# A change to a kernel

A Trainium2 kernel in raw Bass. Each change is traced through the code before it is run; then its result is given, and at the end why.

## The inputs

From the reference program:

~~~python
D_MODEL = 1024
BATCH = 1
SEQ = 512
DEPTH = 2
CHUNK = 64
Q_BLOCK = 128
HEAD_DIM = 64
A_HEADS = D_MODEL // HEAD_DIM
A_KV_HEADS = 4
IDX_HEADS = 8
IDX_DIM = 64
TOPK_MAX = 256
B_HEADS = D_MODEL // HEAD_DIM
D_FF = 4 * D_MODEL
ROPE_THETA = 10000.0
EPS = 1e-6
N_A = DEPTH // 2
N_B = DEPTH - N_A
A_Q = A_HEADS * HEAD_DIM
A_KV = A_KV_HEADS * HEAD_DIM
A_QI = IDX_HEADS * IDX_DIM
A_IN = A_Q + 2 * A_KV + A_QI + IDX_DIM + IDX_HEADS
A_SPLITS = [A_Q, A_Q + A_KV, A_Q + 2 * A_KV, A_Q + 2 * A_KV + A_QI, A_Q + 2 * A_KV + A_QI + IDX_DIM]
B_QK = B_HEADS * HEAD_DIM
B_KV_IN = 2 * B_QK + B_HEADS
N_MIXERS = 2
N_ATTN_LAYERS = (DEPTH + N_MIXERS - 1) // N_MIXERS
N_GMLP_LAYERS = DEPTH // N_MIXERS
N_HEADS = D_MODEL // HEAD_DIM
N_KV_HEADS = N_HEADS // 4
KV_GROUP = N_HEADS // N_KV_HEADS
Q_WIDTH = N_HEADS * HEAD_DIM
KV_WIDTH = N_KV_HEADS * HEAD_DIM
QKV_WIDTH = Q_WIDTH + 2 * KV_WIDTH
ROPE_PAIRS_AXIS = HEAD_DIM // 4
GRID_W = 64
GMLP_FFN = 6 * D_MODEL
N_MOD = 6
def setup_inputs(seed=0):
    out = dict(first_inputs(seed))
    for name, value in second_inputs(seed + 1).items():
        if name != "x":
            out[name + "_2"] = value
    return out
def setup_inputs(seed=0):
    import zlib
    import numpy as np
    out = dict(_drawn_inputs(seed))
    spreads = {}
    factors = {'g_attn_a': 3.299,
     'g_kv': 8.0,
     'g_attn_b': 8.0,
     'g_mlp': 4.682,
     'g_final': 5.289,
     'norm1_g_2': 2.997,
     'attn_q_norm_g_2': 8.0,
     'attn_k_norm_g_2': 8.0,
     'gmlp_b_in_2': 63.414,
     'gmlp_ln_g_2': 40.637,
     'gmlp_ln_b_2': 200.0,
     'gmlp_b_s_2': 43.427,
     'norm2_g_2': 8.0}
    for name, (base, spread) in spreads.items():
        noise = np.random.default_rng([zlib.crc32(name.encode()), seed]).standard_normal(out[name].shape)
        drawn = base * np.exp(spread * noise) if base else spread * noise
        out[name] = __import__('jax').numpy.asarray(drawn.astype(out[name].dtype))
    for name, factor in factors.items():
        out[name] = (out[name] * factor).astype(out[name].dtype)
    return out
~~~

## The kernel

This version passes the check below. Parts that the changes do not touch are left out, as marked.

~~~python
from contextlib import ExitStack
import numpy as np
import concourse.bass as bass
from concourse import mybir
ALU = mybir.AluOpType
ACT_F = mybir.ActivationFunctionType
F32 = mybir.dt.float32
F32R = mybir.dt.float32r
P = 128
S = 512
D = 1024
NT = S // P
KC = D // P
UC = 256
EPS = 1e-6
BIG = 1e30
USED = -3e38
SHUT = -1e38
STAGE = 99
class Engine:
    def __init__(self, sem):
        self.sem, self.count, self.seen, self.eng = sem, 0, {}, None
    def wait(self, waits):
        for sem, value in flat(waits):
            if self.seen.get(sem.name, 0) < value:
                self.seen[sem.name] = value
                self.eng.wait_ge(sem, value)
    def __call__(self, issue, *waits, inc=True):
        self.wait(waits)
        done = issue(self.eng)
        if not inc:
            return None
        done.then_inc(self.sem, 1)
        self.count += 1
        return (self.sem, self.count)
    def last(self):
        return (self.sem, self.count)
class Loader(Engine):
    def __init__(self):
        self.at, self.seen, self.eng = {}, {}, None
    def load(self, sem, issue, *waits):
        self.wait(waits)
        issue(self.eng).then_inc(sem, 16)
        self.at[sem.name] = self.at.get(sem.name, 0) + 16
        return (sem, self.at[sem.name])
def flat(waits):
    for w in waits:
        if w is None:
            continue
        if isinstance(w, tuple) and len(w) == 2 and isinstance(w[1], int):
            yield w
        else:
            yield from flat(w)
class Buf:
    def __init__(self, ap, free=()):
        self.ap, self.ready, self.free = ap, [], list(free)
class Split:
    def __init__(self, hi, lo, free=()):
        self.hi, self.lo = hi, lo
        self.ready = [[] for _ in range(KC)]
        self.free = list(free)
def program(nc, t, consts, out):
    with ExitStack() as ctx:
        PE, ACT, DVE, POOL = (Engine(ctx.enter_context(nc.semaphore(n))) for n in ("pe", "act", "dve", "pool"))
        SP, ACTQ = Loader(), Loader()
        for engine, issuer in ((PE, nc.tensor), (ACT, nc.scalar), (DVE, nc.vector), (POOL, nc.gpsimd), (SP, nc.sync), (ACTQ, nc.scalar)):
            engine.eng = issuer
        body(nc, ctx, t, consts, out, PE, ACT, DVE, POOL, SP, ACTQ)
def body(nc, ctx, t, consts, out, PE, ACT, DVE, POOL, SP, ACTQ):
    def sem(name):
        return ctx.enter_context(nc.semaphore(name))
    def sb(name, shape, dt=F32, stack=ctx):
        return stack.enter_context(nc.sbuf_tensor(name, shape, dt))
    banks = [Buf(ctx.enter_context(nc.psum_tensor(f"bank{i}", [P, 512], F32))) for i in range(8)]
    HT = sb("HT", [P, KC, S])
    h_ready = [[] for _ in range(KC)]
    X = Split(sb("Xhi", [P, KC, S], F32R), sb("Xlo", [P, KC, S], F32R))
    NRAW, NSP = 2, 2
    raw = [Buf(sb(f"raw{i}", [P, KC, UC])) for i in range(NRAW)]
    raw_sem = [sem(f"raw_in{i}") for i in range(NRAW)]
    whi = [sb(f"whi{i}", [P, KC, UC], F32R) for i in range(NSP)]
    wlo = [sb(f"wlo{i}", [P, KC, UC], F32R) for i in range(NSP)]
    wfree = [[] for _ in range(NSP)]
    tmp = [Buf(sb(f"tmp{i}", [P, S])) for i in range(4)]
    held = [Buf(sb(f"held{i}", [P, S])) for i in range(3)]
    rstd = Buf(sb("rstd", [P, S]))
    rope = [None]
    ident = sb("ident", [P, P])
    ones = sb("ones", [P, P])
    mean = sb("mean", [P, P])
    head_mean = sb("head_mean", [P, P])
    perm = [sb(f"perm{i}", [P, P]) for i in range(2)]
    one_hot = sb("one_hot", [P, 16])
    eps = sb("eps", [P, 1])
    V1 = sb("V1", [P, 114])
    V2 = sb("V2", [P, 96])
    bf = sb("bf", [P, 16])
    cond = sb("cond", [P, 3, KC])
    MOD = [sb(f"MOD{i}", [P, 48]) for i in range(2)]
    GM = sb("GM", [P, 4, KC])
    acc = [Buf(sb(f"acc{i}", [P, UC])) for i in range(2)]
    stats = sb("stats", [P, 6, 4])
    stat = [Buf(stats[:, i, :]) for i in range(6)]
    bst = sb("bst", [P, NT, 6, 6])
    mv = sb("mv", [P, NT, 2])
    rsv = sb("rsv", [P, NT])
    nmr = sb("nmr", [P, NT])
    tmp_at = [0]
    def scratch():
        b = tmp[tmp_at[0] % len(tmp)]
        tmp_at[0] += 1
        return b
    held_at = [0]
    def hold():
        b = held[held_at[0] % len(held)]
        held_at[0] += 1
        return b
    later = []
    def defer(n, fn):
        later.append([n, fn])
    def tick(force=False):
        for item in later:
            item[0] -= 1
        while True:
            due = [item for item in later if force or item[0] <= 0]
            if not due:
                return
            later.remove(due[0])
            due[0][1]()
    s_const = sem("const_in")
    def const(dst, name):
        src = consts[name]
        return SP.load(s_const, lambda e, dst=dst, src=src: e.dma_start(dst, src))
    s_ident = sem("ident_in")
    i_in = SP.load(s_ident, lambda e: e.dma_start(ident[:], consts["ident"]))
    DVE(lambda e: e.memset(mean[:], 1.0 / D))
    DVE(lambda e: e.memset(ones[:], 1.0))
    d_const = DVE(lambda e: e.memset(eps[:], EPS))
    s_vec = sem("vec_in")
    def phase_end():
        return [PE.last(), ACT.last(), DVE.last(), POOL.last()]
    def block_of(w, r0, c0, n):
        return w[r0:r0 + D, c0:c0 + n].rearrange("(c p) n -> p c n", p=P)
    plan = []
    def plan_cols(name, w, c0, n, r0=0):
        for c in range(c0, c0 + n, UC):
            k = min(UC, c0 + n - c)
            plan.append((name, block_of(w, r0, c, k), k))
# ... lines 149 to 151 left out
        def up_g(g):
            plan_cols(name + "u", up, g * D, D)
        def down_g(g):
            plan_cols(name + "d", down, 0, D, r0=g * D)
# ... lines 156 to 196 left out
    def load_next():
        n = loaded[0]
        if n >= len(plan):
            return
        name, src, k = plan[n]
        k = UC if name == "ada" else k
        place = raw[n % NRAW]
        loads[n] = SP.load(raw_sem[n % NRAW], lambda e, place=place, src=src, k=k: e.dma_start(place.ap[:, :, 0:k], src), place.free)
        place.free = []
        loaded[0] += 1
    gemm_no = [0]
    def split_next():
        while split_at[0] < len(plan):
            n = split_at[0]
            split_at[0] += 1
            if n >= loaded[0]:
                load_next()
            name, _, k = plan[n]
            place = raw[n % NRAW]
            if name == "ada":
                ada_unit(place, loads[n], *k)
                load_next()
                continue
            slot = gemm_no[0] % NSP
            gemm_no[0] += 1
            hi, lo = whi[slot], wlo[slot]
            ready = []
            for c0, c1 in ((0, KC // 2), (KC // 2, KC)):
                a = ACT(lambda e: e.activation(hi[:, c0:c1, 0:k], place.ap[:, c0:c1, 0:k], ACT_F.Copy), loads[n], wfree[slot])
                p = POOL(lambda e: e.tensor_tensor(
                    lo[:, c0:c1, 0:k], place.ap[:, c0:c1, 0:k], hi[:, c0:c1, 0:k].bitcast(F32), ALU.subtract), a, wfree[slot])
                ready += [[a, p]] * (KC // 2)
            place.free = [p]
            splits[n] = (name, slot, ready)
            load_next()
            return
    def ada_unit(place, arrived, layer, col):
# ... lines 234 to 238 left out
        place.free = [tok]
        a.ready = [tok]
        def sums():
            b = banks[7]
            for j in range(2):
                m = PE(lambda e, j=j: e.matmul(b.ap[:, j:j + 1], a.ap[:, j * P:(j + 1) * P], ones[:, 0:1], start=True, stop=True),
                       a.ready, b.free)
            a.free = [m]
            d = DVE(lambda e: e.tensor_tensor(MOD[layer][:, col:col + 2], b.ap[:, 0:2],
                                              V2[:, layer * 48 + col:layer * 48 + col + 2], ALU.add), m, v2_ready)
            b.free = [d]
            mod_ready[layer] = [d]
        defer(3, sums)
    current = []
    def unit(name):
        while used[0] not in splits:
            if plan[used[0]][0] == "ada" and used[0] < split_at[0]:
                used[0] += 1
                continue
            split_next()
        n = used[0]
        used[0] += 1
        got, slot, ready = splits.pop(n)
        assert got == name, (got, name)
        return slot, ready
    gb = [0]
    def gemm_bank():
        b = banks[gb[0] % 4]
        gb[0] += 1
        return b
    def gemm_fm(name, x, n_cols, evac):
        at = 0
        while at < n_cols:
            slot, ready = unit(name)
            split_next()
            k = min(UC, n_cols - at)
            for j in range(0, k, P):
                m_cols = min(P, k - j)
                b = gemm_bank()
                n = 0
                for c in range(KC):
                    for w, v in ((whi, x.hi), (whi, x.lo), (wlo, x.hi)):
                        m = PE(lambda e, w=w, v=v, c=c, j=j, n=n, b=b, m_cols=m_cols: e.matmul(
                            b.ap[0:m_cols, :], w[slot][:, c, j:j + m_cols], v[:, c, :], start=(n == 0), stop=(n == 3 * KC - 1)),
                            ready[c], b.free, x.ready[c], inc=(n == 3 * KC - 1))
                        n += 1
                x.free = [m]
                wfree[slot] = [m]
                tick()
                evac((at + j) // P, b, m)
            at += k
    def gemm_tm(name, x, n_cols, evac):
        at = 0
        while at < n_cols:
            slot, ready = unit(name)
            split_next()
            k = min(UC, n_cols - at)
            for i in range(NT):
                b = gemm_bank()
                n = 0
                for c in range(KC):
                    for v, w in ((x.hi, whi), (x.hi, wlo), (x.lo, whi)):
                        m = PE(lambda e, w=w, v=v, c=c, i=i, n=n, b=b, k=k: e.matmul(
                            b.ap[:, 0:k], v[:, c, i * P:(i + 1) * P], w[slot][:, c, 0:k], start=(n == 0), stop=(n == 3 * KC - 1)),
                            ready[c], b.free, x.ready[c], inc=(n == 3 * KC - 1))
                        n += 1
                x.free = [m]
                wfree[slot] = [m]
                tick()
                evac(i, at, k, b, m)
            at += k
    def to_split(full, ready, x, c):
        a = ACT(lambda e: e.activation(x.hi[:, c, :], full, ACT_F.Copy), ready, x.free)
        d = (POOL if c % 3 == 1 else DVE)(lambda e: e.tensor_tensor(x.lo[:, c, :], full, x.hi[:, c, :].bitcast(F32), ALU.subtract), a)
        x.ready[c] = [a, d]
        return d
    def square(c):
        b, q = banks[6], hold()
        a = ACT(lambda e: e.activation(q.ap[:], HT[:, c, :], ACT_F.Square), h_ready[c], q.free)
        def add():
            q.free = [PE(lambda e: e.matmul(b.ap[:], mean[:], q.ap[:], start=(c == 0), stop=(c == KC - 1)), a, b.free, d_const)]
        defer(1, add)
    def mean_square():
        tick(force=True)
        b, m = banks[6], PE.last()
        a = ACT(lambda e: e.activation(rstd.ap[:], b.ap[:], ACT_F.Sqrt, bias=eps[:, 0:1]), m, rstd.free)
        b.free = [a]
        d = DVE(lambda e: e.reciprocal(rstd.ap[:], rstd.ap[:]), a)
        rstd.ready = [d]
    def normed(x, gain, shift, ready):
        for c in range(KC):
            q = scratch()
            d = DVE(lambda e, q=q, c=c: e.scalar_tensor_tensor(q.ap[:], HT[:, c, :], gain[:, c:c + 1], rstd.ap[:], ALU.mult, ALU.mult),
                    rstd.ready, ready, q.free)
            if shift is not None:
                d = DVE(lambda e, q=q, c=c: e.tensor_scalar(q.ap[:], q.ap[:], shift[:, c:c + 1], None, ALU.add), d)
            rstd.free = [d]
            q.free = [to_split(q.ap[:], d, x, c)]
    def add_to_h(o, b, m, gate=None, ready=(), last=True):
        if gate is None:
            d = DVE(lambda e: e.tensor_tensor(HT[:, o, :], b.ap[:], HT[:, o, :], ALU.add), m, h_ready[o])
        else:
            d = DVE(lambda e: e.scalar_tensor_tensor(HT[:, o, :], b.ap[:], gate[:, o:o + 1], HT[:, o, :], ALU.mult, ALU.add), m, h_ready[o], ready)
        b.free = [d]
        h_ready[o] = [d]
        if last:
            square(o)
    def mlp(name, gate=None, ready=()):
        with ExitStack() as region:
            free = phase_end()
            H = [Split(sb(f"{name}Hhi{i}", [P, KC, S], F32R, region), sb(f"{name}Hlo{i}", [P, KC, S], F32R, region), free) for i in range(2)]
            def up(g):
                h = H[g % 2]
                write_after = list(h.free)
                def evac(o, b, m):
                    q, r = scratch(), scratch()
                    a = ACT(lambda e: e.activation(q.ap[:], b.ap[:], ACT_F.Relu), m, q.free)
                    b.free = [a]
                    a2 = ACT(lambda e: e.activation(h.hi[:, o, :], q.ap[:], ACT_F.Square), a, write_after)
                    d = DVE(lambda e: e.tensor_tensor(r.ap[:], q.ap[:], q.ap[:], ALU.mult), a, r.free)
                    q.free = [a2, d]
                    d = DVE(lambda e: e.tensor_tensor(h.lo[:, o, :], r.ap[:], h.hi[:, o, :].bitcast(F32), ALU.subtract), a2, d, write_after)
                    r.free = [d]
                    h.ready[o] = [a2, d]
                gemm_fm(name + "u", X, D, evac)
            def down(g):
                gemm_fm(name + "d", H[g % 2], D, lambda o, b, m: add_to_h(o, b, m, gate, ready, g == 3 and name != "m3"))
            for f, g in ((up, 0), (up, 1), (down, 0), (up, 2), (down, 1), (up, 3), (down, 2), (down, 3)):
                f(g)
    rb = [0]
    def rotate(src, ready, p, rows, done):
        b, CS = banks[4], rope[0]
        rb[0] += 1
        m = PE(lambda e: e.matmul(b.ap[0:rows, :], perm[p][0:rows, 0:rows], src.ap[0:rows, :], start=True, stop=True), ready, b.free, c_ready)
        r = scratch()
        d = DVE(lambda e: e.tensor_tensor(r.ap[0:rows, :], b.ap[0:rows, :], CS.ap[0:rows, 1, :], ALU.mult), m, r.free, CS.ready)
        b.free = [d]
        q = POOL(lambda e: e.tensor_tensor(src.ap[0:rows, :], src.ap[0:rows, :], CS.ap[0:rows, 0, :], ALU.mult), m, ready, CS.ready)
        d = done(src, r, [d, q])
        src.free, r.free = [d], [d]
    def add_into(dst, ready_list, on=None):
        def done(x1, x2, ready):
            d = (on or DVE)(lambda e: e.tensor_tensor(dst, x1.ap[:], x2.ap[:], ALU.add), ready)
            ready_list.append(d)
            return d
        return done
    def add_twice(dsts, ready_list):
        def done(x1, x2, ready):
            for i, dst in enumerate(dsts):
                for half in range(2):
                    d = DVE(lambda e, i=i, half=half, dst=dst: e.tensor_tensor(
                        dst[64 * half:64 * half + 64, :], x1.ap[64 * i:64 * i + 64, :], x2.ap[64 * i:64 * i + 64, :], ALU.add), ready)
            ready_list.append(d)
            return d
        return done
    def copy_out(b, m, rows=P):
        q = hold()
        a = ACT(lambda e: e.activation(q.ap[0:rows, :], b.ap[0:rows, :], ACT_F.Copy), m, q.free)
        b.free = [a]
        return q, a
    def attention(heads_q, heads_k, heads_v, mask, width, extra, ready, x, PB, PT):
        scale = 0.125
        steps = [(h, i) for h in range(16) for i in range(NT)]
        prob = {}
        write_after = list(x.free)
        def scores(n):
            h, i = steps[n]
            w = width(i)
            b, pb, st = banks[n % 3], PB[n % len(PB)], stat[n % len(stat)]
            q, k = heads_q(h, i), heads_k(h, w)
            e2 = extra(h, i, w) if extra else None
            m = PE(lambda e: e.matmul(b.ap[:, 0:w], q, k, start=True, stop=e2 is None), ready, b.free)
            if e2:
                l2, r2, tok = e2
                m = PE(lambda e: e.matmul(b.ap[:, 0:w], l2, r2, start=False, stop=True), tok)
                extra_free(h, m)
            mk = mask(i, w) if mask else None
            if mk is not None:
                d = DVE(lambda e: e.tensor_tensor_reduce(pb.ap[:, 0:w], b.ap[:, 0:w], mk, -scale, 3e38, ALU.add, ALU.min, st.ap[:, 0:1]),
                        m, pb.free, st.free)
            else:
                d = DVE(lambda e: e.tensor_scalar(pb.ap[:, 0:w], b.ap[:, 0:w], -scale, None, ALU.mult, ALU.min, accum_out=st.ap[:, 0:1]),
                        m, pb.free, st.free)
            b.free = [d]
            a = ACT(lambda e: e.activation(pb.ap[:, 0:w], pb.ap[:, 0:w], ACT_F.Exp, bias=st.ap[:, 0:1], scale=-1.0, accum_out=st.ap[:, 1:2]), d)
            d = DVE(lambda e: e.reciprocal(st.ap[:, 2:3], st.ap[:, 1:2]), a)
            g = DVE(lambda e: e.tensor_scalar(pb.ap[:, 0:w], pb.ap[:, 0:w], st.ap[:, 2:3], None, ALU.mult), d)
            st.free = [g]
            prob[n] = g
        def turn(n):
            h, i = steps[n]
            w = width(i)
            b, pb, pt = banks[(3, 4, 7)[n % 3]], PB[n % len(PB)], PT[h % 2]
            for j in range(0, w, P):
                m = PE(lambda e, j=j: e.transpose(b.ap[:, j:j + P], pb.ap[:, j:j + P], ident[:]), prob[n], b.free)
            pb.free = [m]
            dst = pt.ap[:, 0:w // P, i * P:(i + 1) * P]
            src = b.ap[:, 0:w].rearrange("p (j q) -> p j q", q=P)
            if n % 2:
                v = ACT(lambda e: e.activation(dst, src, ACT_F.Copy), m, pt.free)
            else:
                v = DVE(lambda e: e.tensor_copy(dst, src), m, pt.free)
            b.free = [v]
            if i == 0:
                pt.ready = []
            pt.ready.append(v)
        def values(h):
            b, pt = banks[5 + (h // 2) % 2], PT[h % 2]
            o = 64 * (h % 2)
            full = width(0) == S
            for j in range(NT):
                q0 = 0 if full else j * P
                v = heads_v(h, j)
                m = PE(lambda e, j=j, q0=q0, v=v: e.matmul(b.ap[o:o + 64, q0:S], v, pt.ap[:, j, q0:S], start=(j == 0), stop=(j == NT - 1)),
                       pt.ready, b.free)
            pt.free = [m]
            if h % 2:
                c = h // 2
                a = ACT(lambda e: e.activation(x.hi[:, c, :], b.ap[:], ACT_F.Copy), m, write_after)
                d = DVE(lambda e: e.tensor_tensor(x.lo[:, c, :], b.ap[:], x.hi[:, c, :].bitcast(F32), ALU.subtract), a)
                b.free = [d]
                x.ready[c] = [a, d]
        LAG = 4
        for n in range(len(steps) + LAG + 3):
            if LAG <= n < len(steps) + LAG:
                turn(n - LAG)
            if n < len(steps):
                scores(n)
            if n >= LAG + 5 - 1 and (n - LAG - 4) % NT == 0:
                values((n - LAG - 4) // NT)
        values(15)
    extra_hook = [None]
    def extra_free(h, m):
        extra_hook[0](h, m)
    with ExitStack() as region:
        XT = sb("XT", [P, NT, D], F32, region)
        R1 = sb("R1", [114, P], F32, region)
        R2 = sb("R2", [96, P], F32, region)
# ... lines 477 to 479 left out
        VEC = {}
        for name, src, n in (
            ("g_attn_a", t["g_attn_a"][0], 8), ("g_kv", t["g_kv"], 8), ("g_attn_b", t["g_attn_b"][0], 8),
            ("g_mlp0", t["g_mlp"][0], 8), ("g_mlp1", t["g_mlp"][1], 8), ("g_final", t["g_final"], 8),
            ("n1_0", t["norm1_g_2"][0], 8), ("n1_1", t["norm1_g_2"][1], 8), ("n2_0", t["norm2_g_2"][0], 8),
            ("n2_1", t["norm2_g_2"][1], 8), ("c", t["c_2"][0], 8), ("b_in", t["gmlp_b_in_2"][0, 0:3072], 24),
        ):
            v = ACTQ.load(s_vec, lambda e, row=row, n=n, src=src: e.dma_start(R1[row:row + n, :], src.rearrange("(r k) -> r k", k=P)))
            VEC[name] = V1[:, row:row + n]
            row += n
        for name, src in (("qg", t["attn_q_norm_g_2"]), ("kg", t["attn_k_norm_g_2"])):
            for half in range(2):
                v = ACTQ.load(s_vec, lambda e, row=row, half=half, src=src: e.dma_start(R1[row:row + 1, 64 * half:64 * half + 64], src))
            VEC[name] = V1[:, row:row + 1]
            row += 1
        for i in range(2):
# ... lines 496 to 519 left out
        b.free = [d]
        v1_ready = [d]
# ... lines 522 to 524 left out
        b.free = [d]
        v2_ready.append(d)
        mean_square()
        normed(X, VEC["g_attn_a"], None, [v1_ready, h_ready])
        a = ACT(lambda e: e.activation(cond[:, 0, :], VEC["c"], ACT_F.Exp, scale=-1.0), v1_ready)
        d = DVE(lambda e: e.tensor_scalar(cond[:, 0, :], cond[:, 0, :], 1.0, None, ALU.add), a)
        d = DVE(lambda e: e.reciprocal(cond[:, 1, :], cond[:, 0, :]), d)
        d = DVE(lambda e: e.tensor_tensor(cond[:, 2, :], cond[:, 1, :], VEC["c"], ALU.mult), d)
        cond_ready.append(d)
    s_rope = sem("rope_in")
    with ExitStack() as region:
        free = phase_end()
        Q = sb("QA", [P, KC, S], F32, region)
        K2 = [sb(f"KA{i}", [P, S], F32, region) for i in range(4)]
        V = sb("VA", [P, NT, 256], F32, region)
        PB = [Buf(sb(f"PA{i}", [P, S], F32, region), free) for i in range(5)]
        PT = [Buf(sb(f"PTA{i}", [P, NT, S], F32, region), free) for i in range(2)]
        QI = sb("QI", [P, 4, S], F32, region)
        KI = sb("KI", [P, S], F32, region)
        WI = sb("WI", [P, NT, 8], F32, region)
        SC = [Buf(sb(f"SC{i}", [P, S], F32, region), free) for i in range(3)]
        SC2 = Buf(sb("SCW", [P, S], F32, region), free)
        top = Buf(sb("top", [P, 8], F32, region), free)
        M = [sb(f"MA{i}", [P, (i + 1) * P], F32, region) for i in range(NT)]
        rope[0] = Buf(sb("rope_a", [P, 2, S], F32, region))
        rope[0].ready = [SP.load(s_rope, lambda e: e.dma_start(rope[0].ap[:], consts["rope_a"]))]
        i_ready, a_ready = [free], []
        DVE(lambda e: e.memset(M[0][:], 0.0), free)
        mask_ready = [DVE(lambda e: e.memset(M[0][0:64, 64:128], -BIG), DVE.last())]
        def evac_qi(o, b, m):
            q, a = copy_out(b, m)
            defer(1, lambda: rotate(q, a, 0, P, add_into(QI[:, o, :], i_ready)))
        DVE(lambda e: e.memset(top.ap[:], 0.0), free)
        gemm_fm("qi", X, 512, evac_qi)
        def evac_ki(o, b, m):
            q, a = copy_out(b, m, 72)
            bw = banks[6]
            def finish():
                for i in range(NT):
                    mt = PE(lambda e, i=i: e.transpose(bw.ap[:, 8 * i:8 * i + 8], q.ap[64:72, i * P:(i + 1) * P], ident[64:72, 64:72]), a, bw.free)
                w = DVE(lambda e: e.tensor_scalar(WI[:], bw.ap[:, 0:32].rearrange("p (i h) -> p i h", h=8),
                                                  8 ** -0.5 * 64 ** -0.5, None, ALU.mult), mt)
                bw.free = [w]
                i_ready.append(w)
                rotate(q, [a, mt], 0, 64, lambda x1, x2, rdy: ki_add(x1, x2, rdy))
            def ki_add(x1, x2, rdy):
                for half in range(2):
                    d = DVE(lambda e, half=half: e.tensor_tensor(KI[64 * half:64 * half + 64, :], x1.ap[0:64, :], x2.ap[0:64, :], ALU.add), rdy)
                i_ready.append(d)
                return d
            defer(1, finish)
        gemm_fm("ki", X, 72, evac_ki)
        def evac_qa(o, b, m):
            q, a = copy_out(b, m)
            defer(1, lambda: rotate(q, a, 0, P, add_into(Q[:, o, :], a_ready, POOL)))
            select_some(9)
        def select():
            for i in range(1, NT):
                w = (i + 1) * P
                s = SC[i - 1]
                for h in range(8):
                    b = banks[5 + h % 3]
                    o = 64 * (h % 2)
                    m = PE(lambda e, h=h, o=o, i=i, w=w: e.matmul(b.ap[:, 0:w], QI[o:o + 64, h // 2, i * P:(i + 1) * P], KI[o:o + 64, 0:w],
                                                         start=True, stop=True), i_ready, b.free)
                    q = scratch()
# ... lines 591 to 611 left out
        def select_some(n):
            if selecting[0] is None:
                selecting[0] = select()
            for _ in range(n):
                next(selecting[0], None)
        gemm_fm("qa", X, 1024, evac_qa)
        def evac_ka(o, b, m):
            q, a = copy_out(b, m)
            defer(1, lambda: rotate(q, a, 0, P, add_twice([K2[2 * o], K2[2 * o + 1]], a_ready)))
            select_some(9)
        gemm_fm("ka", X, 256, evac_ka)
        def evac_va(i, at, k, b, m):
            a = ACT(lambda e: e.activation(V[:, i, at:at + k], b.ap[:, 0:k], ACT_F.Copy), m, free)
            b.free = [a]
            a_ready.append(a)
            select_some(5)
        gemm_tm("va", X, 256, evac_va)
        tick(force=True)
        select_some(1000)
        attention(
            lambda h, i: Q[64 * (h % 2):64 * (h % 2) + 64, h // 2, i * P:(i + 1) * P],
            lambda h, w: K2[h // 4][64 * (h % 2):64 * (h % 2) + 64, 0:w],
            lambda h, j: V[:, j, 64 * (h // 4):64 * (h // 4) + 64],
            lambda i, w: M[i][:, 0:w], lambda i: (i + 1) * P, None, [a_ready, mask_ready], X, PB, PT)
        gemm_fm("oa", X, 1024, lambda o, b, m: add_to_h(o, b, m))
        tick(force=True)
        end_of_a = phase_end()
    if STAGE >= 2:
        mean_square()
        normed(X, VEC["g_mlp0"], None, [v1_ready, h_ready])
        mlp("m0")
        tick(force=True)
    if STAGE >= 3:
        with ExitStack() as region:
            mean_square()
            free = phase_end()
            Q = sb("QB", [P, KC, S], F32, region)
            K = sb("KB", [P, KC, S], F32, region)
            V = sb("VB", [P, NT, D], F32, region)
            PB = [Buf(sb(f"PBB{i}", [P, S], F32, region), free) for i in range(5)]
            PT = [Buf(sb(f"PTB{i}", [P, NT, S], F32, region), free) for i in range(2)]
            tsum = sb("tsum", [P, S], F32, region)
            LF = sb("LF", [P, 4, NT * 16], F32, region)
            CK = sb("CK", [P, S], F32, region)
            CQ = sb("CQ", [P, S], F32, region)
            MH = [Buf(sb(f"MH{i}", [P, S], F32, region), free) for i in range(2)]
            s_tsum = sem("tsum_in")
            tri = sb("tri", [P, S], F32, region)
            SP.load(s_tsum, lambda e: e.dma_start(tri[:], consts["tri"]), end_of_a)
            tsum_in = SP.load(s_tsum, lambda e: e.dma_start(tsum[:], consts["tsum"]), end_of_a)
            DVE(lambda e: e.memset(CK[:], 0.0), free)
            for o in (32, 96):
                DVE(lambda e: e.memset(CK[o:o + 16, :], 1.0), DVE.last())
            DVE(lambda e: e.memset(CQ[:], 0.0), free)
            for o in (0, 64):
                c_set = DVE(lambda e: e.memset(CQ[o:o + 16, :], 1.0), DVE.last())
            normed(X, VEC["g_kv"], None, [v1_ready, h_ready])
            f_ready, b_ready = [], [free]
            def evac_f(i, at, k, b, m):
                d = DVE(lambda e: e.tensor_tensor(LF[:, 0, 16 * i:16 * i + 16], b.ap[:, 0:16], bf[:], ALU.add), m, free)
                b.free = [d]
                f_ready.append(d)
            gemm_tm("fb", X, 16, evac_f)
            d0 = DVE(lambda e: e.tensor_scalar(LF[:, 1, :], LF[:, 0, :], 0.0, None, ALU.min), f_ready)
            a = ACT(lambda e: e.activation(LF[:, 2, :], LF[:, 0, :], ACT_F.Abs), f_ready)
            a = ACT(lambda e: e.activation(LF[:, 3, :], LF[:, 2, :], ACT_F.Exp, scale=-1.0), a)
            d = DVE(lambda e: e.tensor_scalar(LF[:, 2, :], LF[:, 3, :], 1.0, None, ALU.add), a)
            a = ACT(lambda e: e.activation(LF[:, 3, :], LF[:, 2, :], ACT_F.Ln), d)
            d_lf = DVE(lambda e: e.tensor_tensor(LF[:, 0, :], LF[:, 1, :], LF[:, 3, :], ALU.subtract), a, d0)
            def running_sum():
                b = banks[6]
                for i in range(NT):
                    m = PE(lambda e, i=i: e.matmul(b.ap[0:16, P * i:S], LF[:, 0, 16 * i:16 * i + 16], tsum[:, 0:S - P * i],
                                                   start=(i == 0), stop=(i == NT - 1)), d_lf, tsum_in, b.free)
                for o in (32, 96):
                    a = ACT(lambda e: e.activation(CQ[o:o + 16, :], b.ap[0:16, :], ACT_F.Copy, scale=8.0), m, c_set)
                for o in (0, 64):
                    d = DVE(lambda e: e.tensor_scalar(CK[o:o + 16, :], b.ap[0:16, :], -8.0, None, ALU.mult), m, a)
                b.free = [d]
                b_ready.extend([a, d])
            defer(1, running_sum)
            def keep(dst):
                def evac(o, b, m):
                    a = ACT(lambda e: e.activation(dst[:, o, :], b.ap[:], ACT_F.Copy), m, free)
                    b.free = [a]
                    b_ready.append(a)
                return evac
            gemm_fm("kb", X, 1024, keep(K))
            def evac_vb(i, at, k, b, m):
                a = ACT(lambda e: e.activation(V[:, i, at:at + k], b.ap[:, 0:k], ACT_F.Copy), m, free)
                b.free = [a]
                b_ready.append(a)
            gemm_tm("vb", X, 1024, evac_vb)
            normed(X, VEC["g_attn_b"], None, [v1_ready, h_ready])
            gemm_fm("qb", X, 1024, keep(Q))
            tick(force=True)
            def decay(h, i, w):
                mh, o = MH[h % 2], 64 * (h % 2)
                if i == 0:
                    g = POOL(lambda e: e.tensor_scalar(mh.ap[:], CK[:], one_hot[:, h:h + 1], None, ALU.mult), b_ready, mh.free, c_ready)
                    mh.ready = [g]
                    mh.free = []
                return CQ[o:o + 48, i * P:(i + 1) * P], mh.ap[o:o + 48, 0:w], mh.ready
            def used_decay(h, m):
                MH[h % 2].free = [m]
            extra_hook[0] = used_decay
            attention(
                lambda h, i: Q[64 * (h % 2):64 * (h % 2) + 64, h // 2, i * P:(i + 1) * P],
                lambda h, w: K[64 * (h % 2):64 * (h % 2) + 64, h // 2, 0:w],
                lambda h, j: V[:, j, 64 * h:64 * h + 64],
                lambda i, w: tri[:, 384 - i * P:384 - i * P + w], lambda i: (i + 1) * P, decay, [b_ready, tsum_in], X, PB, PT)
            gemm_fm("ob", X, 1024, lambda o, b, m: add_to_h(o, b, m))
            tick(force=True)
    if STAGE >= 4:
        mean_square()
        normed(X, VEC["g_mlp1"], None, [v1_ready, h_ready])
        mlp("m1")
        tick(force=True)
        mean_square()
        for c in range(KC):
            d = DVE(lambda e, c=c: e.scalar_tensor_tensor(HT[:, c, :], HT[:, c, :], VEC["g_final"][:, c:c + 1], rstd.ap[:], ALU.mult, ALU.mult),
                    rstd.ready, v1_ready, h_ready[c])
            h_ready[c] = [d]
            tick()
            square(c)
        rstd.free = [d]
    gm_ready = []
    def mod_gains(layer):
        for k, norm in ((0, "n1"), (1, "n2")):
            sc = MOD[layer][:, 8 + 24 * k:16 + 24 * k]
            d = DVE(lambda e, sc=sc, k=k, norm=norm: e.scalar_tensor_tensor(GM[:, 2 * layer + k, :], sc, 1.0, VEC[f"{norm}_{layer}"], ALU.add, ALU.mult),
                    mod_ready[layer], v1_ready)
        gm_ready[:] = [d]
    def mod(layer, k):
        return MOD[layer][:, 8 * k:8 * k + 8]
    if STAGE >= 5:
        mod_gains(0)
        mod_gains(1)
        mean_square()
        normed(X, GM[:, 0, :], mod(0, 0), [gm_ready, h_ready])
        with ExitStack() as region:
            free = phase_end()
            rope[0] = Buf(sb("rope_b", [P, 2, S], F32, region))
            rope[0].ready = [SP.load(s_rope, lambda e: e.dma_start(rope[0].ap[:], consts["rope_b"]), free)]
            Q = sb("QC", [P, KC, S], F32, region)
            K2 = [sb(f"KC{i}", [P, S], F32, region) for i in range(4)]
            V = sb("VC", [P, NT, 256], F32, region)
            PB = [Buf(sb(f"PC{i}", [P, S], F32, region), free) for i in range(5)]
            PT = [Buf(sb(f"PTC{i}", [P, NT, S], F32, region), free) for i in range(2)]
            a_ready = [free]
            def head_norm(gain, done):
                def evac(o, b, m):
                    q, a = copy_out(b, m)
                    def norm():
                        r = scratch()
                        s = ACT(lambda e: e.activation(r.ap[:], q.ap[:], ACT_F.Square), a, r.free)
                        bm = banks[6]
                        mm = PE(lambda e: e.matmul(bm.ap[:], head_mean[:], r.ap[:], start=True, stop=True), s, bm.free)
                        s = ACT(lambda e: e.activation(r.ap[:], bm.ap[:], ACT_F.Sqrt, bias=eps[:, 0:1]), mm)
                        bm.free = [s]
                        d = DVE(lambda e: e.reciprocal(r.ap[:], r.ap[:]), s)
                        d = DVE(lambda e: e.scalar_tensor_tensor(q.ap[:], q.ap[:], gain, r.ap[:], ALU.mult, ALU.mult), d)
                        r.free = [d]
                        defer(1, lambda: rotate(q, d, 1, P, done(o)))
                    defer(1, norm)
                return evac
            gemm_fm("kc", X, 256, head_norm(VEC["kg"], lambda o: add_twice([K2[2 * o], K2[2 * o + 1]], a_ready)))
            def evac_vc(i, at, k, b, m):
                a = ACT(lambda e: e.activation(V[:, i, at:at + k], b.ap[:, 0:k], ACT_F.Copy), m, free)
                b.free = [a]
                a_ready.append(a)
            gemm_tm("vc", X, 256, evac_vc)
            gemm_fm("qc", X, 1024, head_norm(VEC["qg"], lambda o: add_into(Q[:, o, :], a_ready)))
            tick(force=True)
            attention(
                lambda h, i: Q[64 * (h % 2):64 * (h % 2) + 64, h // 2, i * P:(i + 1) * P],
                lambda h, w: K2[h // 4][64 * (h % 2):64 * (h % 2) + 64, 0:w],
                lambda h, j: V[:, j, 64 * (h // 4):64 * (h // 4) + 64],
                None, lambda i: S, None, a_ready, X, PB, PT)
            gemm_fm("oc", X, 1024, lambda o, b, m: add_to_h(o, b, m, mod(0, 2)))
            tick(force=True)
    if STAGE >= 6:
        mean_square()
        normed(X, GM[:, 1, :], mod(0, 3), [gm_ready, h_ready])
        mlp("m2", mod(0, 5))
        tick(force=True)
    if STAGE >= 7:
        mean_square()
        normed(X, GM[:, 2, :], mod(1, 0), [gm_ready, h_ready])
        with ExitStack() as region:
            free = phase_end()
            VT = sb("VT", [P, NT, 3072], F32, region)
# ... lines 804 to 806 left out
            with ExitStack() as sub:
# ... lines 808 to 820 left out
                    def turn_now():
                        b = banks[4 + k % 2]
                        for g in range(4):
                            m = PE(lambda e: e.transpose(b.ap[:, g * P:(g + 1) * P], w.ap[:, g * P:(g + 1) * P], ident[:]), ld, b.free)
                        w.free = [m]
                        d = DVE(lambda e: e.tensor_copy(wsT[:, 4 * k:4 * k + 4, :].rearrange("p g q -> p (g q)"), b.ap[:]), m, free)
                        b.free = [d]
                        turned.append(d)
# ... lines 829 to 831 left out
                v_ready = [[] for _ in range(NT)]
                def evac_gv(i, at, k, b, m):
                    d = DVE(lambda e: e.tensor_tensor(VT[:, i, at:at + k], b.ap[:, 0:k], row_a.ap[:, at:at + k], ALU.add), m, row_a.ready)
                    b.free = [d]
                    a = ACT(lambda e: e.activation(VT[:, i, at:at + k], VT[:, i, at:at + k], ACT_F.Gelu), d)
                    v_ready[i].append(a)
                    if at % 512:
                        s = DVE(lambda e, f=at // 512: e.bn_stats(bst[:, i, f, :], VT[:, i, 512 * f:512 * f + 512]), v_ready[i])
                        v_ready[i] = [s]
# ... lines 841 to 856 left out
            Y = Split(sb("Yhi", [P, KC, S], F32R, region), sb("Ylo", [P, KC, S], F32R, region), free)
# ... lines 858 to 880 left out
                def evac_gu(o, b, m, g=g, write_after=write_after):
                    q = hold()
                    j = 8 * g + o
                    a = ACT(lambda e: e.activation(q.ap[:], b.ap[:], ACT_F.Gelu, bias=VEC["b_in"][:, j:j + 1]), m, q.free)
                    b.free = [a]
                    defer(2, lambda: mix(j, q, a, write_after))
# ... lines 887 to 894 left out
        tick(force=True)
    s_out = sem("out_done")
    with ExitStack() as region:
        free = phase_end()
        O = sb("O", [P, NT, D], F32, region)
        for i in range(NT):
# ... lines 901 to 913 left out
            o_done = SP.load(s_out, lambda e, i=i: e.dma_start(out[0, i * P:(i + 1) * P, :], O[:, i, :]), vs)
    SP.wait([o_done])
def shape_constants():
    f = np.float32
# ... lines 918 to 921 left out
    rope_a = np.stack([np.tile(c, (4, 1)), np.concatenate([-s, s, -s, s])], 1)
# ... lines 923 to 938 left out
    one_hot = np.tile(np.eye(32, 16, dtype=f), (4, 1))
# ... lines 940 to 944 left out
def kernel(**inputs):
# ... lines 946 to 951 left out
    for name in inputs:
        a = _np.ascontiguousarray(inputs[name])
        arrays[f"in_{name}"] = a
        t[name] = nc.dram_tensor(f"in_{name}", a.shape, _mybir.dt.from_np(a.dtype), kind="ExternalInput").ap()
    for name, a in shape_constants().items():
        a = _np.ascontiguousarray(a)
        arrays[f"const_{name}"] = a
        consts[name] = nc.dram_tensor(f"const_{name}", a.shape, _mybir.dt.from_np(a.dtype), kind="ExternalInput").ap()
    out = nc.dram_tensor("out_0", (1, S, D), F32, kind="ExternalOutput").ap()
# ... lines 961 to 964 left out
~~~

## The check

Each version is built for the chip and then run in the instruction-level simulator with its race detector on. The run must end, and the outputs must be finite and agree with the reference within bounds. A version can fail by a data race, a semaphore race, a deadlock, NaN or inf, wrong values, a read of memory that it has not written, or a refusal by the build. The simulator fills memory that was never written with NaN and refuses most reads of bytes that still belong to an earlier tile. The race detector takes semaphore waits and drains, with what follows from them, as order. Queue order serves between TensorE's matmuls and transposes, except in the row-tile case below; on another engine it does not order a compute instruction's write after an earlier compute instruction's read, whatever the distance. It also counts as data races, when nothing orders them, two engines on one PSUM bank and 32-partition quadrant, reads included; two matmuls from different row tiles of one tiling mode into one bank and quadrant; and two Pool instructions in which different Q7 cores both read or both write the same 16 partitions, the cores being counted from each operand's start partition. A wait on an engine's compute instruction covers its earlier compute instructions. Most reads of SBUF or PSUM bytes last written under another tensor's name are refused, padding included.

## Change 1, to the kernel above

~~~diff
--- before.py
+++ after.py
@@ -87,7 +87,8 @@
     rope = [None]
     ident = sb("ident", [P, P])
     ones = sb("ones", [P, P])
-    mean = sb("mean", [P, P])
+    mean = sb("mean", [P, 1])
+    rcol = sb("rcol", [P, 2 * NT])
     head_mean = sb("head_mean", [P, P])
     perm = [sb(f"perm{i}", [P, P]) for i in range(2)]
     one_hot = sb("one_hot", [P, 16])
@@ -266,8 +267,11 @@
         b = banks[gb[0] % 4]
         gb[0] += 1
         return b
-    def gemm_fm(name, x, n_cols, evac):
+    def gemm_fm(name, x, n_cols, evac, first=False):
         at = 0
+        if first:
+            gemm_fm_first(name, x, evac)
+            at = UC
         while at < n_cols:
             slot, ready = unit(name)
             split_next()
@@ -287,6 +291,23 @@
                 tick()
                 evac((at + j) // P, b, m)
             at += k
+    def gemm_fm_first(name, x, evac):
+        slot, ready = unit(name)
+        split_next()
+        pair = [gemm_bank(), gemm_bank()]
+        for c in range(KC):
+            for j, b in enumerate(pair):
+                for n, (w, v) in enumerate(((whi, x.hi), (whi, x.lo), (wlo, x.hi))):
+                    m = PE(lambda e: e.matmul(b.ap[:], w[slot][:, c, j * P:(j + 1) * P], v[:, c, :],
+                                              start=(c == 0 and n == 0), stop=(c == KC - 1 and n == 2)),
+                           ready[c], b.free, x.ready[c], inc=(c == KC - 1 and n == 2))
+                    if m:
+                        b.ready = [m]
+        x.free = [m]
+        wfree[slot] = [m]
+        for j, b in enumerate(pair):
+            tick()
+            evac(j, b, b.ready)
     def gemm_tm(name, x, n_cols, evac):
         at = 0
         while at < n_cols:
@@ -307,33 +328,55 @@
                 tick()
                 evac(i, at, k, b, m)
             at += k
-    def to_split(full, ready, x, c):
-        a = ACT(lambda e: e.activation(x.hi[:, c, :], full, ACT_F.Copy), ready, x.free)
-        d = (POOL if c % 3 == 1 else DVE)(lambda e: e.tensor_tensor(x.lo[:, c, :], full, x.hi[:, c, :].bitcast(F32), ALU.subtract), a)
-        x.ready[c] = [a, d]
-        return d
     def square(c):
         b, q = banks[6], hold()
         a = ACT(lambda e: e.activation(q.ap[:], HT[:, c, :], ACT_F.Square), h_ready[c], q.free)
         def add():
-            q.free = [PE(lambda e: e.matmul(b.ap[:], mean[:], q.ap[:], start=(c == 0), stop=(c == KC - 1)), a, b.free, d_const)]
+            for i in range(NT):
+                m = PE(lambda e: e.matmul(b.ap[:, i:i + 1], q.ap[:, i * P:(i + 1) * P], mean[:], start=(c == 0 and i == 0),
+                                          stop=(c == KC - 1 and i == NT - 1), skip_group_check=True), a, b.free, d_const)
+            q.free = [m]
         defer(1, add)
     def mean_square():
         tick(force=True)
         b, m = banks[6], PE.last()
-        a = ACT(lambda e: e.activation(rstd.ap[:], b.ap[:], ACT_F.Sqrt, bias=eps[:, 0:1]), m, rstd.free)
+        a = ACT(lambda e: e.activation(rcol[:, 0:NT], b.ap[:, 0:NT], ACT_F.Sqrt, bias=eps[:, 0:1]), m)
+        d = DVE(lambda e: e.reciprocal(rcol[:, NT:2 * NT], rcol[:, 0:NT]), a)
+        for i in range(NT):
+            m = PE(lambda e: e.matmul(b.ap[:, i * P:(i + 1) * P], rcol[:, NT + i:NT + i + 1].to_broadcast([P, P]), ident[:],
+                                      start=True, stop=True), a, d, i_in)
+        a = ACT(lambda e: e.activation(rstd.ap[:], b.ap[:], ACT_F.Copy), m, rstd.free)
         b.free = [a]
-        d = DVE(lambda e: e.reciprocal(rstd.ap[:], rstd.ap[:]), a)
-        rstd.ready = [d]
+        rstd.ready = [a]
     def normed(x, gain, shift, ready):
+        def first(c):
+            q = scratch()
+            d = DVE(lambda e: e.scalar_tensor_tensor(q.ap[:], HT[:, c, :], gain[:, c:c + 1], rstd.ap[:], ALU.mult, ALU.mult),
+                    rstd.ready, ready, q.free)
+            rstd.free = [d]
+            if shift is None:
+                a = ACT(lambda e: e.activation(x.hi[:, c, :], q.ap[:], ACT_F.Copy), d, x.free)
+            else:
+                a = ACT(lambda e: e.activation(x.hi[:, c, :], q.ap[:], ACT_F.Identity, bias=shift[:, c:c + 1]), d, x.free)
+            q.free = [a]
+            return c, q, d, a
+        def second(c, q, d, a):
+            hi, lo = x.hi[:, c, :].bitcast(F32), x.lo[:, c, :]
+            if shift is not None:
+                p = DVE(lambda e: e.scalar_tensor_tensor(lo, q.ap[:], shift[:, c:c + 1], hi, ALU.add, ALU.subtract), a)
+            elif c % 3 == 1:
+                p = POOL(lambda e: e.tensor_tensor(lo, q.ap[:], hi, ALU.subtract), d, a)
+            else:
+                p = DVE(lambda e: e.tensor_tensor(lo, q.ap[:], hi, ALU.subtract), a)
+            q.free = [p]
+            x.ready[c] = [a, p]
+        behind = None
         for c in range(KC):
-            q = scratch()
-            d = DVE(lambda e, q=q, c=c: e.scalar_tensor_tensor(q.ap[:], HT[:, c, :], gain[:, c:c + 1], rstd.ap[:], ALU.mult, ALU.mult),
-                    rstd.ready, ready, q.free)
-            if shift is not None:
-                d = DVE(lambda e, q=q, c=c: e.tensor_scalar(q.ap[:], q.ap[:], shift[:, c:c + 1], None, ALU.add), d)
-            rstd.free = [d]
-            q.free = [to_split(q.ap[:], d, x, c)]
+            now = first(c)
+            if behind:
+                second(*behind)
+            behind = now
+        second(*behind)
     def add_to_h(o, b, m, gate=None, ready=(), last=True):
         if gate is None:
             d = DVE(lambda e: e.tensor_tensor(HT[:, o, :], b.ap[:], HT[:, o, :], ALU.add), m, h_ready[o])
@@ -360,7 +403,7 @@
                     d = DVE(lambda e: e.tensor_tensor(h.lo[:, o, :], r.ap[:], h.hi[:, o, :].bitcast(F32), ALU.subtract), a2, d, write_after)
                     r.free = [d]
                     h.ready[o] = [a2, d]
-                gemm_fm(name + "u", X, D, evac)
+                gemm_fm(name + "u", X, D, evac, first=(g == 0))
             def down(g):
                 gemm_fm(name + "d", H[g % 2], D, lambda o, b, m: add_to_h(o, b, m, gate, ready, g == 3 and name != "m3"))
             for f, g in ((up, 0), (up, 1), (down, 0), (up, 2), (down, 1), (up, 3), (down, 2), (down, 3)):
@@ -421,7 +464,11 @@
                         m, pb.free, st.free)
             b.free = [d]
             a = ACT(lambda e: e.activation(pb.ap[:, 0:w], pb.ap[:, 0:w], ACT_F.Exp, bias=st.ap[:, 0:1], scale=-1.0, accum_out=st.ap[:, 1:2]), d)
-            d = DVE(lambda e: e.reciprocal(st.ap[:, 2:3], st.ap[:, 1:2]), a)
+            prob[n] = a
+        def divide(n):
+            w = width(steps[n][1])
+            pb, st = PB[n % len(PB)], stat[n % len(stat)]
+            d = DVE(lambda e: e.reciprocal(st.ap[:, 2:3], st.ap[:, 1:2]), prob[n])
             g = DVE(lambda e: e.tensor_scalar(pb.ap[:, 0:w], pb.ap[:, 0:w], st.ap[:, 2:3], None, ALU.mult), d)
             st.free = [g]
             prob[n] = g
@@ -464,6 +511,8 @@
                 turn(n - LAG)
             if n < len(steps):
                 scores(n)
+            if 1 <= n < len(steps) + 1:
+                divide(n - 1)
             if n >= LAG + 5 - 1 and (n - LAG - 4) % NT == 0:
                 values((n - LAG - 4) // NT)
         values(15)
@@ -555,7 +604,7 @@
             q, a = copy_out(b, m)
             defer(1, lambda: rotate(q, a, 0, P, add_into(QI[:, o, :], i_ready)))
         DVE(lambda e: e.memset(top.ap[:], 0.0), free)
-        gemm_fm("qi", X, 512, evac_qi)
+        gemm_fm("qi", X, 512, evac_qi, first=True)
         def evac_ki(o, b, m):
             q, a = copy_out(b, m, 72)
             bw = banks[6]
@@ -659,13 +708,13 @@
             tri = sb("tri", [P, S], F32, region)
             SP.load(s_tsum, lambda e: e.dma_start(tri[:], consts["tri"]), end_of_a)
             tsum_in = SP.load(s_tsum, lambda e: e.dma_start(tsum[:], consts["tsum"]), end_of_a)
-            DVE(lambda e: e.memset(CK[:], 0.0), free)
+            normed(X, VEC["g_kv"], None, [v1_ready, h_ready])
+            POOL(lambda e: e.memset(CK[:], 0.0), free, POOL.last())
             for o in (32, 96):
-                DVE(lambda e: e.memset(CK[o:o + 16, :], 1.0), DVE.last())
-            DVE(lambda e: e.memset(CQ[:], 0.0), free)
+                POOL(lambda e: e.memset(CK[o:o + 16, :], 1.0), POOL.last())
+            POOL(lambda e: e.memset(CQ[:], 0.0), POOL.last())
             for o in (0, 64):
-                c_set = DVE(lambda e: e.memset(CQ[o:o + 16, :], 1.0), DVE.last())
-            normed(X, VEC["g_kv"], None, [v1_ready, h_ready])
+                c_set = POOL(lambda e: e.memset(CQ[o:o + 16, :], 1.0), POOL.last())
             f_ready, b_ready = [], [free]
             def evac_f(i, at, k, b, m):
                 d = DVE(lambda e: e.tensor_tensor(LF[:, 0, 16 * i:16 * i + 16], b.ap[:, 0:16], bf[:], ALU.add), m, free)
@@ -703,7 +752,7 @@
                 b_ready.append(a)
             gemm_tm("vb", X, 1024, evac_vb)
             normed(X, VEC["g_attn_b"], None, [v1_ready, h_ready])
-            gemm_fm("qb", X, 1024, keep(Q))
+            gemm_fm("qb", X, 1024, keep(Q), first=True)
             tick(force=True)
             def decay(h, i, w):
                 mh, o = MH[h % 2], 64 * (h % 2)
@@ -775,7 +824,7 @@
                         defer(1, lambda: rotate(q, d, 1, P, done(o)))
                     defer(1, norm)
                 return evac
-            gemm_fm("kc", X, 256, head_norm(VEC["kg"], lambda o: add_twice([K2[2 * o], K2[2 * o + 1]], a_ready)))
+            gemm_fm("kc", X, 256, head_norm(VEC["kg"], lambda o: add_twice([K2[2 * o], K2[2 * o + 1]], a_ready)), first=True)
             def evac_vc(i, at, k, b, m):
                 a = ACT(lambda e: e.activation(V[:, i, at:at + k], b.ap[:, 0:k], ACT_F.Copy), m, free)
                 b.free = [a]
~~~

### Trace

1. Hunks in order.
- `mean` becomes [P,1]; new `rcol` [P,8].
- `gemm_fm` gains `first`; new `gemm_fm_first` interleaves two gemm banks over c.
- `to_split` is removed.
- `square` issues four N=1 matmuls into bank6 columns 0..3.
- `mean_square` writes `rcol`, broadcasts through PE into bank6, and ACT copies the result to `rstd`.
- `normed` is split into `first`/`second`, one chunk apart (tmp, X, shift).
- mlp `up(0)` uses `first`.
- `scores` loses its divide; new `divide(n-1)` (PB, stat, `prob`).
- qi, qb, kc use `first=True`.
- CK/CQ memsets move to POOL, after `normed`.

2. `gemm_fm_first`. The lambdas run inside `__call__`, so late binding is harmless. `start` falls at c=0,n=0 for each bank; two consecutive `gemm_bank()` calls give two different banks, so neither start clears the other's bits. `inc` fires at c=7,n=2: `b.ready=[m]` per bank. The final `m` belongs to bank j=1 and is the last matmul, so `x.free` and `wfree[slot]` cover all 48. For kc, n_cols=256: at=UC ends the while loop. For qi (512), one more unit runs with o=2,3. Did the pair's `b.free` go stale? No `tick` or evac runs between `gemm_bank()` and the matmuls, and `b.free` is read at issue. Waits on `x.ready[c]` and `ready[c]` are kept.

3. `square` accumulation. q slice [128 features,128 tokens] is stationary, `mean` [128,1] moving; out[token,1] lands in column i. At c=0,i=0 start clears bank6's bits on all four quadrants and writes column 0; i=1..3 find clear bits and overwrite; c≥1 add. The Trainium skill, "PSUM — Partial Sum Buffer", lists this idiom: first_mm only on the first matmul in the bank, disjoint columns. The adds of one round come in c order through `defer(1, add)`. An N=1 fp32 matmul with a column as moving operand writes 4-byte elements at aligned columns 0..3, legal under the PSUM write rule. `d_const` is the eps memset, later on DVE than the `mean` memset, so waiting on it covers `mean`.

4. `mean_square`, bank6. ACT Sqrt reads columns 0:4 after `m = PE.last()`. The broadcast matmuls wait `a, d, i_in`, so they write bank6 only after the Sqrt read. Each has start and stop and writes its own 128 columns; a start clears bits, not data. Value: lhsT[k,m]=r[k], rhs=ident, out[m,n]=r[n]: every partition gets token n's factor of tile i, the layout `rstd` had. The ACT Copy waits the last `m` and `rstd.free`, and `b.free=[a]` now names it. The stationary operand has step 0 along the free dim from `to_broadcast`; dim 0 still steps one row, as the partition rule requires. Whether the builder accepts step 0 for weights or `skip_group_check`, the Trainium skill does not say.

5. `rcol` has no free list. Is the next Sqrt write of `rcol[:,0:4]` ordered after the earlier DVE reciprocal read? Earlier chain: reciprocal d → PE broadcast (waits d) → later PE. The new Sqrt waits `PE.last()`, which covers those broadcasts, hence d. The new reciprocal write of `rcol[:,4:8]` waits the Sqrt, which follows the PE reads the same way. Both halves are written before their first read.

6. Removed waits on `rstd`. Readers wait `rstd.ready=[a]`. In stage 3, `normed(g_attn_b)` reuses `rstd` without a new `mean_square`; it is unchanged in between. The g_final loop sets `rstd.free=[d]`, waited by the Copy.

7. `normed`, scratch. first(0) takes tmp k, first(1) k+1, second(0), first(2) k+2, second(1), first(3) k+3, second(2), first(4) k again with `q.free=[p]` from second(0). That `p` waits `a`, so both readers of q are covered, also when p is a DVE instruction: `wait` issues a semaphore wait on its own engine. `x.lo` write: p waits a, a waits `x.free`. q's write d: a waits d. With shift, hi=round(q+shift) and lo=(q+shift)−hi, both fp32 adds; the sum is as before. The `shift` read on ACT is new: a waits d, which waits `ready=[gm_ready,...]`; `mod_gains` DVE instructions waited `mod_ready[layer]` for both layers and gm_ready is the last of them. `scalar_tensor_tensor` inputs and pointer scalar all start at partition 0 in SBUF. POOL operands are SBUF only. Any use of `to_split` in left-out parts (mix and others) is not visible.

8. `divide`. Order at trip n: turn(n−4), scores(n), divide(n−1). n=0: scores(0), prob[0]=a. n=1: scores(1), divide(0) waits a, prob[0]=g. n=4: turn(0) waits g. n=64: divide(63); n=67: turn(63). PB (5): scores(5) waits `pb.free` set by turn(0) at n=4. stat (6): scores(6) waits `st.free` set by divide(0) at n=1. g waits d, which waits the Exp, so the in-place scale follows it. No cycle: DVE waits only on instructions issued earlier.

9. stat across attentions: `st.free` holds the last g of each slot and carries over, so the next attention's first `scores` waits for it.

10. POOL memsets. Each waits `POOL.last()`, chaining them. The first waits `free` (phase end after `mean_square`) and the last POOL subtract of `normed`. Do different cores write the same 16 partitions unordered? CK[32:48] and CK[96:112] both use core 0 by operand start, against CK[:] cores 2 and 6, but each waits for the previous instruction. CQ[:] waits the chain, so it inherits `free`. New region memory: `free` covers all four engines. At a stage where `POOL.last()` counts above 0 the tuple is well formed.

11. Consumers of CK/CQ. `running_sum` ACT writes CQ[32:48], CQ[96:112] after `m, c_set`; c_set is the last memset and covers the earlier ones. The DVE write CK[0:16], CK[64:80] formerly followed the memsets through `a`; it still waits `a`, the last ACT copy. Engine `seen` made ACT wait c_set before the first copy, so CK's zero fill precedes it. `decay` waits `b_ready`, which holds [a,d]; PE reads CQ after `ready` includes `b_ready`.

12. bank6 neighbours. `running_sum` PE waits `b.free`, the Copy into `rstd`. `finish` in ki and `head_norm` do likewise. The c=0 add waits `b.free` from the previous reader. The broadcast matmuls use all 128 rows, so no row-tile pair arises with them.

13. tick timing in `gemm_fm_first`. Deferred work now runs after both banks finish: tick, evac(0), tick, evac(1). For kc: evac0 defers norm0; tick runs norm0 and defers rotate0; evac1 holds a second buffer. `vc` ticks then run norm1, rotate0, rotate1, as before in count. `hold` has 3 buffers and at most 2 are live. A pending ada `sums` with defer(3) sees the same tick count per unit, and `split_next` is called once per unit as before; ada_unit is partly left out. Space growth is negative (mean shrinks 508 B, rcol adds 32 B).

14. Weighing. No unordered pair appears in the printed lines. The riskiest new accesses are the `rcol` rewrites, closed by `m = PE.last()` in `mean_square`, and the interleaved bank6 groups, closed by `start=(c == 0 and i == 0)`. The step-0 stationary operand remains the open build risk. The forecast is a pass.

Verdict before the run: it passes the check (chance of passing: 77 in 100).

### Result

The version failed with a data race.

~~~text
RaceCondition: Serialization hazard (Pool instruction with Q7 core 0 writing SBUF partitions 64-79 then Pool instruction with Q7 core 4 writing SBUF partitions 64-79): the earlier instruction is Pool instruction #135 and engine Pool is only synchronized with Pool instructions through #134 when the current instruction issues; two Q7 cores both reading, or both writing, the same 16 SBUF partitions at the same time can corrupt data and hang the Pool engine (seen on trn2 hardware). Make the Pool engine wait for the earlier instruction's completion before it issues the current one.
Earlier instruction:
I-6057 :  PL Memset wait:S[pool]>=129 out=[dt.float32@CQ_set+32768:[[512, 16], [1, 512]]] mode=Const constant=1065353216  update:S[pool]++1
Current instruction:
I-6061 :  PL TensorTensor wait:S[act]>=364 out=[dt.float32r@wlo0_set:[[2048, 128], [1, 1024]]] in=[dt.float32@raw0_set:[[2048, 128], [1, 1024]], dt.float32@whi0_set:[[2048, 128], [1, 1024]]] op=AluOpType.subtract  update:S[pool]++1
~~~

## Trying a fix

The earlier instruction is the last new memset: offset 32768 over a row of 512 is partition 64, so it is `CQ[o:o + 16, :]` with `o = 64`. Cores count from the operand's start, so core 0 writes 64-79. Its wait, `S[pool]>=129`, covers only the memset before it, hence "through #134". The current instruction is the subtract in `split_next`, which starts at partition 0, so core 4 writes 64-79 of `wlo0`. Its wait is `S[act]>=364`; nothing covers #135. Moving the memsets to POOL set this off: `POOL.last()` orders each memset after its predecessor, but none orders later Pool work after `c_set`. One Pool wait after the loop covers every follower; a wait in `split_next` would cover one caller. No other printed Pool operand starts above partition 0.

~~~diff
--- before.py
+++ after.py
@@ -716,4 +716,5 @@
             for o in (0, 64):
                 c_set = POOL(lambda e: e.memset(CQ[o:o + 16, :], 1.0), POOL.last())
+            POOL.wait([c_set])
             f_ready, b_ready = [], [free]
             def evac_f(i, at, k, b, m):
~~~

`POOL.wait([c_set])` makes Pool wait for memset #135, and with it the earlier ones, before the next subtract issues. It waits for work already issued on the same engine, so no cycle can form, and it changes neither a count nor any memory. The remaining risk is a fault the stop hid in the later stages: the shifted `normed`, `kc` with `first=True`, or left-out lines. Their printed waits look complete, so a pass is expected. Chance of passing: 85 in 100.

The patched version passed the check.

The run confirms that waiting on `c_set` removes the reported pair; the patched version was not run on a chip. This is a cure by real ordering. It gives up only the overlap of the last memset with later Pool work. The cause's "No other printed Pool operand starts above partition 0" is false: `CK[o:o + 16, :]` starts at 32 and 96, and each of those memsets is followed by one that waits. The statement that a wait in `split_next` "would cover one caller" is false as well: `unit`, `gemm_fm`, `gemm_fm_first` and `gemm_tm` all call `split_next`, and a Pool wait issued there would also hold the Pool instructions behind it. The wait after the loop has the advantage that it does not depend on which Pool instruction comes next. No other place needs mending.

## Why change 1 failed

The Trainium skill, "GPSIMD Engine Reference", states that consecutive Pool instructions are no barrier between Q7 cores. The check counts cores from each operand's start partition, and the rule needs no common tensor: it suffices that different Q7 cores both read or both write the same 16 partitions with nothing ordering the two instructions.

Before the change these memsets ran on DVE, and every printed Pool instruction had operands starting at partition 0. On trn2 such a meeting has been seen to corrupt data and hang the engine; whether it happens depends on timing.

The trace in hindsight. Step 10 asked the right question, "Do different cores write the same 16 partitions unordered?", and closed it with "each waits for the previous instruction". That covers pairs inside the chain only; the Pool instruction after the last memset was not visited. Step 11 followed `c_set` to the ACT and DVE instructions that use CQ and CK, but this hazard needs no shared tensor.

The printed code shows it: `gemm_tm("fb", X, 16, evac_f)` follows, and `split_next` issues a 128-partition POOL subtract that waits on `a, wfree[slot]`, neither of which covers `c_set`.

Step 14's "No unordered pair appears in the printed lines" is therefore false. Step 13's order of deferred work is wrong too: rotate0 enters `later` during the tick before evac1 defers norm1, so the next tick runs rotate0 before norm1. That has no part in the failure.

To carry over. When a Pool operand starts above partition 0, compare it with the Pool instructions before and after it, whatever tensors they touch. Where different Q7 cores, counted from each operand's start partition, both read or both write the same 16 partitions, semaphore waits or drains must order the two instructions. The end of a chained block needs this comparison as much as its inside.
